# A change to a kernel

A Trainium2 kernel in Tile. Each change is traced through the code before it is run; then its result is given, and at the end why.

## The inputs

From the reference program:

~~~python
D_MODEL = 1024
BATCH = 1
SEQ = 1024
DEPTH = 1
CHUNK = 64
N_MIXERS = 2
SB_HEADS = 16
SB_HEAD_DIM = D_MODEL // SB_HEADS
Q_BLOCK = 128
LRU_WIDTH = D_MODEL
LRU_BLOCKS = 16
LRU_BLOCK_W = LRU_WIDTH // LRU_BLOCKS
LRU_C = 8.0
CONV_W = 4
D_FF = 2816
NORM_EPS = 1e-6
kernel_name = "macaron_stickbreak_rglru_hybrid"
_drawn_inputs = setup_inputs
def setup_inputs(seed: int = 0) -> dict:
    key = jax.random.key(seed)
    keys = iter(jax.random.split(key, 40))
    def normal(shape, scale):
        return jax.random.normal(next(keys), shape, jnp.float32) * scale
    def gain(n):
        return 1.0 + normal((n,), 0.02)
    def lam_init(n):
        a_c = jax.random.uniform(next(keys), (n,), jnp.float32, 0.9, 0.999)
        a = a_c ** (1.0 / LRU_C)
        return jnp.log(a) - jnp.log1p(-a)
    d, f, w = D_MODEL, D_FF, LRU_WIDTH
    p = {}
    p["x"] = normal((BATCH, SEQ, d), 1.0)
    p["l0_ff1_norm"] = gain(d)
    p["l0_ff1_w_in"] = normal((d, 2 * f), d ** -0.5)
    p["l0_ff1_w_out"] = normal((f, d), f ** -0.5)
    p["l0_mix_norm"] = gain(d)
    p["l0_sb_w_qkv"] = normal((d, 3 * SB_HEADS * SB_HEAD_DIM), d ** -0.5)
    p["l0_sb_q_norm"] = gain(SB_HEAD_DIM)
    p["l0_sb_k_norm"] = gain(SB_HEAD_DIM)
    p["l0_sb_w_o"] = normal((SB_HEADS * SB_HEAD_DIM, d), d ** -0.5)
    p["l0_ff2_norm"] = gain(d)
    p["l0_ff2_w_in"] = normal((d, 2 * f), d ** -0.5)
    p["l0_ff2_w_out"] = normal((f, d), f ** -0.5)
    p["l1_ff1_norm"] = gain(d)
    p["l1_ff1_w_in"] = normal((d, 2 * f), d ** -0.5)
    p["l1_ff1_w_out"] = normal((f, d), f ** -0.5)
    p["l1_mix_norm"] = gain(d)
    p["l1_lru_w_in"] = normal((d, 2 * w), d ** -0.5)
    p["l1_lru_conv_w"] = normal((CONV_W, w), CONV_W ** -0.5)
    p["l1_lru_conv_b"] = normal((w,), 0.01)
    p["l1_lru_w_r"] = normal((LRU_BLOCKS, LRU_BLOCK_W, LRU_BLOCK_W), LRU_BLOCK_W ** -0.5)
    p["l1_lru_b_r"] = normal((w,), 0.01)
    p["l1_lru_w_i"] = normal((LRU_BLOCKS, LRU_BLOCK_W, LRU_BLOCK_W), LRU_BLOCK_W ** -0.5)
    p["l1_lru_b_i"] = normal((w,), 0.01)
    p["l1_lru_lambda"] = lam_init(w)
    p["l1_lru_w_o"] = normal((w, d), w ** -0.5)
    p["l1_ff2_norm"] = gain(d)
    p["l1_ff2_w_in"] = normal((d, 2 * f), d ** -0.5)
    p["l1_ff2_w_out"] = normal((f, d), f ** -0.5)
    return p
def setup_inputs(seed=0):
    import zlib
    import numpy as np
    out = dict(_drawn_inputs(seed))
    spreads = {}
    factors = {'l0_ff1_norm': 5.878,
     'l0_mix_norm': 4.449,
     'l0_sb_q_norm': 8.0,
     'l0_sb_k_norm': 8.0,
     'l0_ff2_norm': 8.0}
    for name, (base, spread) in spreads.items():
        noise = np.random.default_rng([zlib.crc32(name.encode()), seed]).standard_normal(out[name].shape)
        drawn = base * np.exp(spread * noise) if base else spread * noise
        out[name] = __import__('jax').numpy.asarray(drawn.astype(out[name].dtype))
    for name, factor in factors.items():
        out[name] = (out[name] * factor).astype(out[name].dtype)
    return out
~~~

## The kernel

This version passes the check below. Lines that stand in the diff are not repeated here, as marked.

~~~python
from contextlib import ExitStack
import concourse.bass as bass
import concourse.tile as tile
from concourse import mybir
from concourse._compat import with_exitstack
from concourse.masks import make_identity
F32 = mybir.dt.float32
F32R = mybir.dt.float32r
I32 = mybir.dt.int32
AF = mybir.ActivationFunctionType
ALU = mybir.AluOpType
AX = mybir.AxisListType
PSUM = bass.MemoryType.PSUM
P = 128
T = 1024
D = 1024
F = 2816
H = 16
DH = 64
NT = T // P
KD = D // P
NJ = F // P
NP = H // 2
EPS = 1e-6
NHALF = 512
@with_exitstack
def macaron_kernel(ctx, tc, x, g1, w1_in, w1_out, gm, w_qkv, gq, gk, w_o, g2, w2_in, w2_out, out):
    nc = tc.nc
# ... lines 29 to 46 stand in the diff
        ha = pool.tile(shape, F32, name="rs_ha")
        u = pool.tile(shape, F32, name="rs_u")
        y = pool.tile(shape, F32, name="rs_y")
        dve.tensor_scalar(a, ss, inv_n, EPS, op0=ALU.mult, op1=ALU.add)
        dve.tensor_scalar(y.bitcast(I32), a.bitcast(I32), -0.5, -550020641.0, op0=ALU.mult, op1=ALU.add)
        dve.tensor_scalar(ha, a, 0.5, None, op0=ALU.mult)
        for _ in range(3):
            dve.tensor_tensor(u, y, ha, op=ALU.mult)
# ... lines 55 to 176 stand in the diff
                pv = ps[:, 2 * P :].rearrange("p (a b) -> p a b", b=DH)
                vh = vst[:, tb, 0:4:3, :]
# ... lines 179 to 330 stand in the diff
    arrays = {k: np.ascontiguousarray(v) for k, v in arrays.items()}
    nc = bacc.Bacc("TRN2", target_bir_lowering=False, num_devices=1)
    aps = {
        k: nc.dram_tensor(k, v.shape, mybir.dt.from_np(v.dtype), kind="ExternalInput").ap()
        for k, v in arrays.items()
    }
    aps["out"] = nc.dram_tensor("out", (T, D), F32, kind="ExternalOutput").ap()
    with tile.TileContext(nc) as tc:
        macaron_kernel(tc, **aps)
    r = run_bass_kernel_spmd(nc, [arrays], core_ids=[0])
    return np.ascontiguousarray(r.results[0]["out"][::-1])[None]
~~~

## The check

Each version is built for the chip and then run in the instruction-level simulator with its race detector on. The run must end, and the outputs must be finite and agree with the reference within bounds. A version can fail by a data race, a semaphore race, a deadlock, NaN or inf, wrong values, a read of memory that it has not written, or a refusal by the build. The simulator fills memory that was never written with NaN and refuses most reads of bytes that still belong to an earlier tile. Tile gives a tile its slot at its first write; tiles of one tag take their slots in the order in which the code first writes them, while other ready work may be reordered; a deadlock over slots is found when the kernel is built.

## Change 1, to the kernel above

~~~diff
--- before.py
+++ after.py
@@ -29,18 +29,24 @@
     act, dve, pool_e, pe, sp = nc.scalar, nc.vector, nc.gpsimd, nc.tensor, nc.sync
     cpool = ctx.enter_context(tc.tile_pool(name="cpool", bufs=1))
     dram = ctx.enter_context(tc.tile_pool(name="dram", bufs=1, space=bass.MemoryType.DRAM))
+    psum = ctx.enter_context(tc.tile_pool(name="psum", bufs=1, space=PSUM))
+    BANKS = {"bz": 3, "bq": 2, "bt": 2, "bo": 1}
+    ROUND = ("bq", "bq", "bt", "bt", "bo")
+    turn = [0]
+    def bank(tag):
+        return psum.tile([P, NHALF], F32, name=tag, bufs=BANKS[tag])
+    def any_bank():
+        turn[0] += 1
+        return bank(ROUND[turn[0] % len(ROUND)])
     ident = cpool.tile([P, P], F32, name="ident")
     make_identity(nc, ident)
-    gains = {}
-    for name, src in (("g1", g1), ("gm", gm), ("g2", g2), ("gq", gq), ("gk", gk)):
-        t = cpool.tile(list(src.shape), F32, name=name + "_sb")
-        sp.dma_start(t, src)
-        gains[name] = t
     xh = cpool.tile([P, KD, T], F32R, name="xh")
     xl = cpool.tile([P, KD, T], F32R, name="xl")
-    def split(raw, hi, lo):
+    x_keep = dram.tile([T, D], F32, name="x_keep")
+    o_keep = dram.tile([NP * P, T], F32, name="o_keep")
+    def split(raw, hi, lo, engine=None):
         act.activation(hi, raw, AF.Copy)
-        dve.tensor_tensor(lo, raw, hi.bitcast(F32), op=ALU.subtract)
+        (engine or dve).tensor_tensor(lo, raw, hi.bitcast(F32), op=ALU.subtract)
     def rsqrt(pool, ss, inv_n):
         shape = list(ss.shape)
         a = pool.tile(shape, F32, name="rs_a")
@@ -55,122 +61,138 @@
             dve.tensor_tensor(u, u, y, op=ALU.mult)
             dve.scalar_tensor_tensor(out=y, in0=u, scalar=1.5, in1=y, op0=ALU.subtract, op1=ALU.mult)
         return y
-    def norm(pool, ppool, x_sb, gain):
-        for half in range(2):
-            ss = pool.tile([P, 4], F32, name="ss")
-            for i in range(4):
-                junk = pool.tile([P, D], F32, name="junk")
-                act.activation(junk, x_sb[:, half * 4 + i, :], AF.Square, accum_out=ss[:, i : i + 1])
-            r = rsqrt(pool, ss, 1.0 / D)
-            xs = pool.tile([P, 4, D], F32, name="xs", bufs=1)
-            for i in range(4):
-                dve.tensor_scalar(xs[:, i, :], x_sb[:, half * 4 + i, :], r[:, i : i + 1], None, op0=ALU.mult)
-            for k in range(KD):
-                tp = ppool.tile([P, NHALF], F32, name="tp")
-                for i in range(4):
-                    pe.transpose(tp[:, i * P : (i + 1) * P], xs[:, i, k * P : (k + 1) * P], ident)
-                cols = slice(half * NHALF, (half + 1) * NHALF)
-                act.activation(xh[:, k, cols], tp, AF.Copy, scale=gain[:, k : k + 1])
-                dve.scalar_tensor_tensor(
-                    out=xl[:, k, cols], in0=tp, scalar=gain[:, k : k + 1],
-                    in1=xh[:, k, cols].bitcast(F32), op0=ALU.mult, op1=ALU.subtract,
-                )
-    def mm3(dst, pairs):
+    def load_gain(pool, g):
+        t = pool.tile([P, D], F32, name="gain", bufs=1)
+        sp.dma_start(t, g.broadcast_to([P, D]))
+        return t
+    def norm(pool, x_sb, tbs, gain):
+        n = len(tbs)
+        ss = pool.tile([P, n], F32, name="ss")
+        xs = []
+        for i, tb in enumerate(tbs):
+            t = pool.tile([P, D], F32, name="xs")
+            act.activation(t, x_sb[:, tb, :], AF.Square, accum_out=ss[:, i : i + 1])
+            xs.append(t)
+        r = rsqrt(pool, ss, 1.0 / D)
+        for i, tb in enumerate(tbs):
+            dve.scalar_tensor_tensor(
+                out=xs[i], in0=x_sb[:, tb, :], scalar=r[:, i : i + 1], in1=gain, op0=ALU.mult, op1=ALU.mult
+            )
+            for k0 in range(0, KD, 4):
+                tp = bank("bq")
+                for k in range(4):
+                    pe.transpose(tp[:, k * P : (k + 1) * P], xs[i][:, (k0 + k) * P : (k0 + k + 1) * P], ident)
+                dst = (slice(None), slice(k0, k0 + 4), slice(tb * P, (tb + 1) * P))
+                split(tp.rearrange("p (k c) -> p k c", c=P), xh[dst], xl[dst])
+    def mm3(dst, pairs, start=True, stop=True):
         n = len(pairs)
         for i, ((ah, al), (bh, bl)) in enumerate(pairs):
-            pe.matmul(dst, ah, bh, start=i == 0, stop=False)
+            pe.matmul(dst, ah, bh, start=start and i == 0, stop=False)
             pe.matmul(dst, ah, bl, start=False, stop=False)
-            pe.matmul(dst, al, bh, start=False, stop=i == n - 1)
-    def ffn(x_sb, w_in, w_out, done):
-        with ExitStack() as s:
-            wp = s.enter_context(tc.tile_pool(name="ffn_w", bufs=2))
-            hp = s.enter_context(tc.tile_pool(name="ffn_h", bufs=2))
-            pp = s.enter_context(tc.tile_pool(name="ffn_ps", bufs=4, space=PSUM))
-            raw_in = raw_out = None
-            for j in range(NJ):
-                if j % 2 == 0:
-                    raw_in = []
-                    for part in range(2):
-                        r = wp.tile([P, KD, 2 * P], F32, name="raw_in", bufs=3)
-                        c0 = part * F + j * P
-                        sp.dma_start(r, w_in[:, c0 : c0 + 2 * P].rearrange("(k p) c -> p k c", p=P))
-                        raw_in.append(r)
-                    raw_out = wp.tile([P, 2, D], F32, name="raw_out", bufs=1)
-                    sp.dma_start(raw_out, w_out[j * P : (j + 2) * P, :].rearrange("(j p) c -> p j c", p=P))
+            pe.matmul(dst, al, bh, start=False, stop=stop and i == n - 1)
+    HALVES = [slice(c * NHALF, (c + 1) * NHALF) for c in range(2)]
+    def raw_tile(wp):
+        return wp.tile([P, D], F32, name="raw", bufs=5)
+    def part_tile(wp):
+        return wp.tile([P, D], F32R, name="part", bufs=12)
+    def ffn_weights(wp, w_in, w_out, j):
+        res = []
+        for part in range(3):
+            r = raw_tile(wp)
+            if part < 2:
+                c0 = part * F + j * P
+                sp.dma_start(
+                    r.rearrange("p (k c) -> p k c", c=P), w_in[:, c0 : c0 + P].rearrange("(k p) c -> p k c", p=P)
+                )
+            else:
+                sp.dma_start(r, w_out[j * P : (j + 1) * P, :])
+            h_, l_ = part_tile(wp), part_tile(wp)
+            split(r, h_, l_)
+            res.append((h_, l_))
+        return res
+    def ffn(wp, hp, x_sb, w_in, w_out, done):
+        for j in range(NJ):
+            (gh, gl), (uh, ul), (oh, ol) = ffn_weights(wp, w_in, w_out, j)
+            hh = hp.tile([P, T], F32R, name="hh")
+            hl = hp.tile([P, T], F32R, name="hl")
+            for c in HALVES:
                 ps = []
-                for part in range(2):
-                    wh = wp.tile([P, KD, P], F32R, name=f"wh{part}")
-                    wl = wp.tile([P, KD, P], F32R, name=f"wl{part}")
-                    split(raw_in[part][:, :, (j % 2) * P : (j % 2 + 1) * P], wh, wl)
-                    t = pp.tile([P, T], F32, name="mm")
-                    for half in range(2):
-                        c = slice(half * NHALF, (half + 1) * NHALF)
-                        mm3(t[:, c], [((wh[:, k, :], wl[:, k, :]), (xh[:, k, c], xl[:, k, c])) for k in range(KD)])
+                for wh, wl in ((gh, gl), (uh, ul)):
+                    t = bank("bz")
+                    ks = [slice(k * P, (k + 1) * P) for k in range(KD)]
+                    mm3(t, [((wh[:, s], wl[:, s]), (xh[:, k, c], xl[:, k, c])) for k, s in enumerate(ks)])
                     ps.append(t)
-                woh = wp.tile([P, D], F32R, name="woh")
-                wol = wp.tile([P, D], F32R, name="wol")
-                split(raw_out[:, j % 2, :], woh, wol)
-                hs = hp.tile([P, T], F32, name="hs")
+                hs = hp.tile([P, NHALF], F32, name="hs")
                 act.activation(hs, ps[0], AF.Silu)
                 dve.tensor_tensor(hs, ps[1], hs, op=ALU.mult)
-                hh = hp.tile([P, T], F32R, name="hh")
-                hl = hp.tile([P, T], F32R, name="hl")
-                split(hs, hh, hl)
-                for tb in range(NT):
-                    o = pp.tile([P, D], F32, name="mm")
-                    tc_ = slice(tb * P, (tb + 1) * P)
-                    for half in range(2):
-                        c = slice(half * NHALF, (half + 1) * NHALF)
-                        mm3(o[:, c], [((hh[:, tc_], hl[:, tc_]), (woh[:, c], wol[:, c]))])
+                split(hs, hh[:, c], hl[:, c])
+            for tb in range(NT):
+                t = slice(tb * P, (tb + 1) * P)
+                for c in HALVES:
+                    o = any_bank()
+                    mm3(o, [((hh[:, t], hl[:, t]), (oh[:, c], ol[:, c]))])
                     dve.scalar_tensor_tensor(
-                        out=x_sb[:, tb, :], in0=o, scalar=0.5, in1=x_sb[:, tb, :], op0=ALU.mult, op1=ALU.add
+                        out=x_sb[:, tb, c], in0=o, scalar=0.5, in1=x_sb[:, tb, c], op0=ALU.mult, op1=ALU.add
                     )
-                    if j == NJ - 1 and done is not None:
-                        done(tb)
-    x_keep = dram.tile([T, D], F32, name="x_keep")
-    o_keep = dram.tile([NP * P, T], F32, name="o_keep")
-    with tc.tile_pool(name="xr", bufs=1) as xr:
-        x_sb = xr.tile([P, NT, D], F32, name="x_sb")
+                if j == NJ - 1:
+                    done(tb)
+    def rows(tb):
+        return slice(tb * P, (tb + 1) * P)
+    with (
+        tc.tile_pool(name="f1w", bufs=1) as wp,
+        tc.tile_pool(name="f1h", bufs=2) as hp,
+        tc.tile_pool(name="f1n", bufs=2) as np_,
+        tc.tile_pool(name="f1x", bufs=1) as xp,
+    ):
+        x_sb = xp.tile([P, NT, D], F32, name="x_sb")
         for tb in range(NT):
-            sp.dma_start(x_sb[:, tb, :], x[tb * P : (tb + 1) * P, :])
-        with tc.tile_pool(name="n1", bufs=2) as np_, tc.tile_pool(name="n1p", bufs=2, space=PSUM) as npp:
-            norm(np_, npp, x_sb, gains["g1"])
-        ffn(x_sb, w1_in, w1_out, lambda tb: sp.dma_start(x_keep[tb * P : (tb + 1) * P, :], x_sb[:, tb, :]))
-        with tc.tile_pool(name="n2", bufs=2) as np_, tc.tile_pool(name="n2p", bufs=2, space=PSUM) as npp:
-            norm(np_, npp, x_sb, gains["gm"])
-    with ExitStack() as s:
-        ep = s.enter_context(tc.tile_pool(name="at_c", bufs=1))
-        wp = s.enter_context(tc.tile_pool(name="at_w", bufs=2))
-        ap = s.enter_context(tc.tile_pool(name="at", bufs=2))
-        zp = s.enter_context(tc.tile_pool(name="at_z", bufs=2, space=PSUM))
-        qp = s.enter_context(tc.tile_pool(name="at_q", bufs=1, space=PSUM))
-        tp_ = s.enter_context(tc.tile_pool(name="at_t", bufs=2, space=PSUM))
-        op = s.enter_context(tc.tile_pool(name="at_o", bufs=1, space=PSUM))
-        first = ep.tile([P, T], F32, name="first")
+            sp.dma_start(x_sb[:, tb, :], x[rows(tb), :])
+        gain = load_gain(np_, g1)
+        for tb in range(0, NT, 2):
+            norm(np_, x_sb, (tb, tb + 1), gain)
+        gain_m = load_gain(np_, gm)
+        def done(tb):
+            sp.dma_start(x_keep[rows(tb), :], x_sb[:, tb, :])
+            if tb % 2:
+                norm(np_, x_sb, (tb - 1, tb), gain_m)
+        ffn(wp, hp, x_sb, w1_in, w1_out, done)
+    with (
+        tc.tile_pool(name="at_w", bufs=3) as wp,
+        tc.tile_pool(name="at_k", bufs=1) as kp,
+        tc.tile_pool(name="at_q", bufs=2) as ap,
+        tc.tile_pool(name="at_p", bufs=2) as zp,
+    ):
+        first = kp.tile([P, T], F32, name="first")
         pool_e.memset(first, 0.0)
         dve.tensor_copy(first[:, :P], ident)
-        for p in range(NP):
+        g_sb = []
+        for nm, src in (("gq", gq), ("gk", gk)):
+            t = kp.tile([P, 1], F32, name=nm + "_sb")
+            sp.dma_start(t, src)
+            g_sb.append(t)
+        def qkv_weights(p):
             wh, wl = [], []
-            for k2 in range(2):
-                raw = wp.tile([P, 4, 3, P], F32, name="raw_qkv", bufs=1)
-                for part in range(3):
-                    c0 = part * D + p * P
-                    sp.dma_start(
-                        raw[:, :, part, :],
-                        w_qkv[k2 * 4 * P : (k2 + 1) * 4 * P, c0 : c0 + P].rearrange("(k p) c -> p k c", p=P),
-                    )
+            for k0 in range(0, KD, 4):
                 h_ = wp.tile([P, 4, 3 * P], F32R, name="wqh")
                 l_ = wp.tile([P, 4, 3 * P], F32R, name="wql")
-                split(raw.rearrange("p k a c -> p k (a c)"), h_, l_)
+                for k in range(k0, k0 + 4, 2):
+                    raw = wp.tile([P, 2, 3, P], F32, name="raw_qkv")
+                    src = w_qkv[k * P : (k + 2) * P, :].rearrange("(k p) (a c) -> p k a c", p=P, a=3)
+                    for i in range(2):
+                        sp.dma_start(raw[:, i], src[:, i, :, p * P : (p + 1) * P])
+                    split(raw.rearrange("p k a c -> p k (a c)"), h_[:, k - k0 : k - k0 + 2], l_[:, k - k0 : k - k0 + 2], pool_e)
                 wh += [h_[:, k, :] for k in range(4)]
                 wl += [l_[:, k, :] for k in range(4)]
-            qk = ap.tile([P, NT, 4, DH], F32, name="qk", bufs=1)
-            vst = ap.tile([P, NT, 4, DH], F32R, name="vst")
+            return wh, wl
+        def qkv(p, state):
+            wh, wl = qkv_weights(p)
+            qk = state["qk"] = ap.tile([P, NT, 4, DH], F32, name="qk", bufs=1)
+            vst = state["v"] = ap.tile([P, NT, 4, DH], F32R, name="vst")
             ssq = ap.tile([P, NT, 4], F32, name="ssq")
             for tb in range(NT):
-                tc_ = slice(tb * P, (tb + 1) * P)
-                ps = qp.tile([P, 3 * P], F32, name="qkv")
-                mm3(ps, [((xh[:, k, tc_], xl[:, k, tc_]), (wh[k], wl[k])) for k in range(KD)])
+                ps = bank("bq")[:, : 3 * P]
+                t = rows(tb)
+                mm3(ps, [((xh[:, k, t], xl[:, k, t]), (wh[k], wl[k])) for k in range(KD)])
                 sq = ap.tile([P, 4, DH], F32, name="sq")
                 act.activation(qk[:, tb].rearrange("p a b -> p (a b)"), ps[:, : 2 * P], AF.Copy)
                 act.activation(sq.rearrange("p a b -> p (a b)"), ps[:, : 2 * P], AF.Square)
@@ -179,152 +201,171 @@
                 act.activation(vh, pv, AF.Copy)
                 dve.tensor_tensor(vst[:, tb, 1:3, :], pv, vh.bitcast(F32), op=ALU.subtract)
                 dve.tensor_reduce(out=ssq[:, tb, :], in_=sq, axis=AX.X, op=ALU.add)
-            r = rsqrt(ap, ssq.rearrange("p a b -> p (a b)"), 1.0 / DH)
-            qkf = qk.rearrange("p a b c -> p (a b) c")
-            dve.tensor_tensor(qkf, qkf, r.unsqueeze(2).to_broadcast([P, NT * 4, DH]), op=ALU.mult)
-            stack = {}
-            for which, g in ((0, "gq"), (1, "gk")):
-                nh = ap.tile([P, T], F32R, name="nat_h", bufs=1)
-                nl = ap.tile([P, T], F32R, name="nat_l", bufs=1)
+                if tb % 4 == 3:
+                    b4 = slice(tb - 3, tb + 1)
+                    r = rsqrt(ap, ssq[:, b4].rearrange("p a b -> p (a b)"), 1.0 / DH)
+                    qkf = qk[:, b4].rearrange("p a b c -> p (a b) c")
+                    pool_e.tensor_tensor(qkf, qkf, r.unsqueeze(2).to_broadcast([P, 16, DH]), op=ALU.mult)
+                yield
+            for hd in range(2):
+                prep(hd, state)
+                yield
+        def prep(hd, state):
+            qk = state["qk"]
+            q_s = ap.tile([P, T], F32R, name="q_s")
+            kh_s = ap.tile([P, T], F32R, name="kh_s")
+            kl_s = ap.tile([P, T], F32R, name="kl_s")
+            state[hd] = q_s, kh_s, kl_s
+            for which in range(2):
+                g = g_sb[which]
                 for half in range(2):
-                    tp = tp_.tile([P, NHALF], F32, name="tp")
+                    tp = bank("bq")
                     for i in range(4):
-                        tb = half * 4 + i
-                        pe.transpose(
-                            tp[:, i * P : (i + 1) * P],
-                            qk[:, tb, 2 * which : 2 * which + 2, :].rearrange("p a b -> p (a b)"), ident,
-                        )
-                    c = slice(half * NHALF, (half + 1) * NHALF)
-                    act.activation(nh[:, c], tp, AF.Copy, scale=gains[g])
+                        src = qk[:, half * 4 + i, 2 * which + hd, :].unsqueeze(1).to_broadcast([P, 2, DH])
+                        pe.transpose(tp[:, i * P : (i + 1) * P], src, ident)
+                    c = HALVES[half]
+                    hi = (q_s, kh_s)[which]
+                    act.activation(hi[:, c], tp, AF.Copy, scale=g)
+                    on = slice(DH, P) if which == 0 else slice(0, P)
+                    lo = (q_s, kl_s)[which]
                     dve.scalar_tensor_tensor(
-                        out=nl[:, c], in0=tp, scalar=gains[g], in1=nh[:, c].bitcast(F32),
+                        out=lo[on, c], in0=tp[on], scalar=g[on], in1=hi[on, c].bitcast(F32),
                         op0=ALU.mult, op1=ALU.subtract,
                     )
-                for hd in range(2):
-                    src = slice(hd * DH, (hd + 1) * DH)
-                    if which == 0:
-                        t = ap.tile([P, T], F32R, name="sq_q")
-                        sp.dma_start(t[0:DH, :].bitcast(F32), nh[src, :].bitcast(F32))
-                        sp.dma_start(t[DH:P, :].bitcast(F32), nl[src, :].bitcast(F32))
-                        stack["q", hd] = t
-                    else:
-                        for nm, n_ in (("kh", nh), ("kl", nl)):
-                            t = ap.tile([P, T], F32R, name="st_" + nm)
-                            sp.dma_start(t[0:DH, :].bitcast(F32), n_[src, :].bitcast(F32))
-                            sp.dma_start(t[DH:P, :].bitcast(F32), n_[src, :].bitcast(F32))
-                            stack[nm, hd] = t
-            o_pair = ap.tile([P, T], F32, name="o_pair", bufs=1)
+        def weights(state, hd, half, fill):
+            q_s, kh_s, kl_s = state[hd]
+            w = []
+            for tb in range(half * 4, half * 4 + 4):
+                L = T - tb * P
+                wt = zp.tile([P, L], F32, name=f"w{tb}", bufs=1)
+                om = zp.tile([P, T], F32, name="om")
+                q = q_s[:, rows(tb)]
+                if tb == 3:
+                    cuts = [(0, 384), (384, 256)]
+                else:
+                    cuts = [(c0, min(NHALF, L - c0)) for c0 in range(0, L, NHALF)]
+                for c0, n in cuts:
+                    z = bank("bz")
+                    s0, off = tb * P + c0, 0
+                    if n == P:
+                        s0, off = s0 - P, P
+                    pe.matmul(z[:, : off + n], q, kh_s[:, s0 : s0 + off + n], start=True, stop=False)
+                    pe.matmul(z[:, : off + n], q, kl_s[:, s0 : s0 + off + n], start=False, stop=True)
+                    act.activation(om[:, c0 : c0 + n], z[:, off : off + n], AF.Sigmoid, scale=-0.125)
+                    act.activation(wt[:, c0 : c0 + n], z[:, off : off + n], AF.Sigmoid, scale=0.125)
+                pool_e.memset(wt[:, 0:1], 0.0)
+                dve.tensor_tensor_scan(om[:, :L], om[:, :L], first[:, :L], initial=0.0, op0=ALU.mult, op1=ALU.max)
+                eng = pool_e if tb >= 4 else dve
+                eng.tensor_tensor(wt[:, 1:], wt[:, 1:], om[:, : L - 1], op=ALU.mult)
+                w.append(wt)
+                fill(tb)
+            return w
+        def values(state, hd, half, w, o_pair):
+            own = slice(hd * DH, (hd + 1) * DH)
+            other = slice((1 - hd) * DH, (2 - hd) * DH)
+            tb0 = half * 4
+            ot = bank("bo")
+            for sb in range(NT - 1, tb0 - 1, -1):
+                n_tb = min(4, sb - tb0 + 1)
+                n = n_tb * P
+                tp = bank("bt")
+                for i in range(n_tb):
+                    c = (sb - tb0 - i) * P
+                    pe.transpose(tp[:, i * P : (i + 1) * P], w[i][:, c : c + P], ident)
+                th = zp.tile([P, NHALF], F32R, name="th")
+                tl = zp.tile([P, NHALF], F32R, name="tl")
+                if n_tb == 1:
+                    pool_e.memset(th[:, P : 2 * P].bitcast(F32), 0.0)
+                    pool_e.memset(tl[:, P : 2 * P].bitcast(F32), 0.0)
+                split(tp[:, :n], th[:, :n], tl[:, :n])
+                n = max(n, 2 * P)
+                vv = state["v"][:, sb, 2 * hd : 2 * hd + 2, :].rearrange("p a b -> p (a b)")
+                pe.matmul(ot[:, :n], vv, th[:, :n], start=sb == NT - 1, stop=False)
+                pe.matmul(ot[:, :n], vv, tl[:, :n], start=False, stop=sb == tb0)
+            tmp = zp.tile([P, NHALF], F32, name="o_tmp", bufs=1)
+            act.activation(tmp[own, :], ot[other, :], AF.Copy)
+            dve.tensor_tensor(o_pair[own, HALVES[half]], ot[own, :], tmp[own, :], op=ALU.add)
+        states = [{} for _ in range(NP)]
+        steps = [qkv(p, states[p]) for p in range(NP)]
+        for _ in steps[0]:
+            pass
+        FILL = {0: 1, 1: 1, 2: 1, 4: 1}
+        late = None
+        for p in range(NP):
+            o_pair = zp.tile([P, T], F32, name="o_pair", bufs=1)
+            def fill(tb):
+                if p + 1 < NP:
+                    for _ in range(FILL.get(tb, 0)):
+                        next(steps[p + 1], None)
             for hd in range(2):
-                q_s, kh_s, kl_s = stack["q", hd], stack["kh", hd], stack["kl", hd]
-                own = slice(hd * DH, (hd + 1) * DH)
-                other = slice((1 - hd) * DH, (2 - hd) * DH)
                 for half in range(2):
-                    tb0 = half * 4
-                    w = {}
-                    for tb in range(tb0, tb0 + 4):
-                        L = T - tb * P
-                        z = zp.tile([P, T], F32, name="z")
-                        if L > NHALF:
-                            cuts = [(0, L // 2), (L // 2, L - L // 2)]
-                        else:
-                            cuts = [(0, L)]
-                        if tb in (0, 1, 2):
-                            cuts = [(0, NHALF), (NHALF, L - NHALF)]
-                        zo = 0
-                        if tb == 3:
-                            cuts, zo = [(0, 384), (384, 256)], 128
-                        if tb == 7:
-                            cuts, zo = [(-P, 256)], 256
-                        for c0, n in cuts:
-                            pz = z[:, zo + c0 : zo + c0 + n]
-                            s0 = tb * P + c0
-                            ql = q_s[:, tb * P : (tb + 1) * P]
-                            pe.matmul(pz, ql, kh_s[:, s0 : s0 + n], start=True, stop=False)
-                            pe.matmul(pz, ql, kl_s[:, s0 : s0 + n], start=False, stop=True)
-                        zz = z[:, zo : zo + L]
-                        wt = ap.tile([P, L], F32, name=f"w{tb}", bufs=1)
-                        om = ap.tile([P, T], F32, name="om")
-                        act.activation(om[:, :L], zz, AF.Sigmoid, scale=-0.125)
-                        act.activation(wt, zz, AF.Sigmoid, scale=0.125)
-                        pool_e.memset(wt[:, 0:1], 0.0)
-                        dve.tensor_tensor_scan(
-                            om[:, :L], om[:, :L], first[:, :L], initial=0.0, op0=ALU.mult, op1=ALU.max
-                        )
-                        dve.tensor_tensor(wt[:, 1:], wt[:, 1:], om[:, : L - 1], op=ALU.mult)
-                        w[tb] = wt
-                    ot = op.tile([P, NHALF], F32, name="ot")
-                    for sb in range(NT - 1, tb0 - 1, -1):
-                        n_tb = min(4, sb - tb0 + 1)
-                        n = n_tb * P
-                        tp = tp_.tile([P, NHALF], F32, name="tp")
-                        for i in range(n_tb):
-                            c = (sb - tb0 - i) * P
-                            pe.transpose(tp[:, i * P : (i + 1) * P], w[tb0 + i][:, c : c + P], ident)
-                        th = ap.tile([P, NHALF], F32R, name="th")
-                        tl = ap.tile([P, NHALF], F32R, name="tl")
-                        if n_tb == 1:
-                            pool_e.memset(th[:, P : 2 * P].bitcast(F32), 0.0)
-                            pool_e.memset(tl[:, P : 2 * P].bitcast(F32), 0.0)
-                        act.activation(th[:, :n], tp[:, :n], AF.Copy)
-                        dve.tensor_tensor(tl[:, :n], tp[:, :n], th[:, :n].bitcast(F32), op=ALU.subtract)
-                        n = max(n, 2 * P)
-                        vv = vst[:, sb, 2 * hd : 2 * hd + 2, :].rearrange("p a b -> p (a b)")
-                        pe.matmul(ot[:, :n], vv, th[:, :n], start=sb == NT - 1, stop=False)
-                        pe.matmul(ot[:, :n], vv, tl[:, :n], start=False, stop=sb == tb0)
-                    tmp = ap.tile([P, NHALF], F32, name="o_tmp", bufs=1)
-                    act.activation(tmp[own, :], ot[other, :], AF.Copy)
-                    dve.tensor_tensor(
-                        o_pair[own, half * NHALF : (half + 1) * NHALF], ot[own, :], tmp[own, :], op=ALU.add
-                    )
-            sp.dma_start(o_keep[p * P : (p + 1) * P, :], o_pair)
-    with tc.tile_pool(name="xr2", bufs=1) as xr:
-        x_sb = xr.tile([P, NT, D], F32, name="x_sb2")
-        for tb in range(NT):
-            sp.dma_start(x_sb[:, tb, :], x_keep[tb * P : (tb + 1) * P, :])
-        with (
-            tc.tile_pool(name="wo", bufs=1) as wp,
-            tc.tile_pool(name="wor", bufs=2) as rp,
-            tc.tile_pool(name="wops", bufs=3, space=PSUM) as pp,
-            tc.tile_pool(name="n3p", bufs=2, space=PSUM) as npp,
-        ):
-            woh = wp.tile([P, NP, D], F32R, name="woh8")
-            wol = wp.tile([P, NP, D], F32R, name="wol8")
-            for k in range(NP):
-                raw = rp.tile([P, D], F32, name="wo_raw")
-                sp.dma_start(raw, w_o[k * P : (k + 1) * P, :])
-                split(raw, woh[:, k, :], wol[:, k, :])
-                ro = rp.tile([P, T], F32, name="o_raw")
-                sp.dma_start(ro, o_keep[k * P : (k + 1) * P, :])
-                split(ro, xh[:, k, :], xl[:, k, :])
+                    w = weights(states[p], hd, half, fill)
+                    if late is not None:
+                        late()
+                    late = lambda a=(states[p], hd, half, w, o_pair): values(*a)
+            if p + 1 < NP:
+                for _ in steps[p + 1]:
+                    pass
+            late()
+            late = None
+            if p < NP - 1:
+                sp.dma_start(o_keep[rows(p), :], o_pair)
+            else:
+                split(o_pair, xh[:, p, :], xl[:, p, :])
+    with (
+        tc.tile_pool(name="f2w", bufs=1) as wp,
+        tc.tile_pool(name="f2h", bufs=2) as hp,
+        tc.tile_pool(name="f2n", bufs=2) as np_,
+        tc.tile_pool(name="f2x", bufs=1) as xp,
+    ):
+        x_sb = xp.tile([P, NT, D], F32, name="x_sb2")
+        gain = load_gain(np_, g2)
+        for c in HALVES:
+            wo = []
+            for k in range(0, NP, 2):
+                raw = raw_tile(wp)
+                sp.dma_start(
+                    raw.rearrange("p (k c) -> p k c", k=2),
+                    w_o[k * P : (k + 2) * P, c].rearrange("(k p) c -> p k c", p=P),
+                )
+                h_, l_ = part_tile(wp), part_tile(wp)
+                split(raw, h_, l_)
+                wo += [(h_[:, s], l_[:, s]) for s in HALVES]
+                if c is HALVES[0]:
+                    for i in range(k, min(k + 2, NP - 1)):
+                        ro = raw_tile(wp)
+                        sp.dma_start(ro, o_keep[rows(i), :])
+                        split(ro, xh[:, i, :], xl[:, i, :])
+            if c is HALVES[0]:
+                for tb in range(NT):
+                    sp.dma_start(x_sb[:, tb, :], x_keep[rows(tb), :])
             for tb in range(NT):
-                tc_ = slice(tb * P, (tb + 1) * P)
-                o = pp.tile([P, D], F32, name="wo_ps")
-                for half in range(2):
-                    c = slice(half * NHALF, (half + 1) * NHALF)
-                    mm3(o[:, c], [((xh[:, k, tc_], xl[:, k, tc_]), (woh[:, k, c], wol[:, k, c])) for k in range(NP)])
-                dve.tensor_tensor(x_sb[:, tb, :], o, x_sb[:, tb, :], op=ALU.add)
-        with tc.tile_pool(name="n3", bufs=2) as np_, tc.tile_pool(name="n3p", bufs=2, space=PSUM) as npp:
-            norm(np_, npp, x_sb, gains["g2"])
-        ffn(x_sb, w2_in, w2_out, lambda tb: sp.dma_start(out[tb * P : (tb + 1) * P, :], x_sb[:, tb, :]))
+                o = any_bank()
+                t = rows(tb)
+                mm3(o, [((xh[:, k, t], xl[:, k, t]), wo[k]) for k in range(NP)])
+                dve.tensor_tensor(x_sb[:, tb, c], o, x_sb[:, tb, c], op=ALU.add)
+                if c is HALVES[1] and tb % 2:
+                    norm(np_, x_sb, (tb - 1, tb), gain)
+        ffn(wp, hp, x_sb, w2_in, w2_out, lambda tb: sp.dma_start(out[rows(tb), :], x_sb[:, tb, :]))
 def kernel(**inputs):
     import numpy as np
     import concourse.bacc as bacc
     from concourse.bass_utils import run_bass_kernel_spmd
-    def cols(g):
-        return np.ascontiguousarray(np.asarray(g).reshape(-1, P).T)
+    def row(g):
+        return np.asarray(g).reshape(1, D)
     def twice(g):
         return np.ascontiguousarray(np.concatenate([g, g]).reshape(P, 1))
     arrays = {
         "x": np.ascontiguousarray(np.asarray(inputs["x"])[0, ::-1]),
-        "g1": cols(inputs["l0_ff1_norm"]),
+        "g1": row(inputs["l0_ff1_norm"]),
         "w1_in": inputs["l0_ff1_w_in"],
         "w1_out": inputs["l0_ff1_w_out"],
-        "gm": cols(inputs["l0_mix_norm"]),
+        "gm": row(inputs["l0_mix_norm"]),
         "w_qkv": inputs["l0_sb_w_qkv"],
         "gq": twice(inputs["l0_sb_q_norm"]),
         "gk": twice(inputs["l0_sb_k_norm"]),
         "w_o": inputs["l0_sb_w_o"],
-        "g2": cols(inputs["l0_ff2_norm"]),
+        "g2": row(inputs["l0_ff2_norm"]),
         "w2_in": inputs["l0_ff2_w_in"],
         "w2_out": inputs["l0_ff2_w_out"],
     }
~~~

### Trace

1. The hunks in order.
 - Setup: one PSUM pool with tags `bz` 3, `bq` 2, `bt` 2, `bo` 1. The `gains` tiles go, the DRAM tiles move up, and `split` gains an engine argument.
 - `norm`: gains become [P, D] rows, with `xs` tiles in pairs and banks from `bq`.
 - `ffn`: tags `raw` (5) and `part` (12), with half-width `hs` and outputs in `any_bank()`.
 - Phase 1: `done` now runs the second norm.
 - Attention: generator `qkv`, `prep` with a broadcast transpose, `weights`, delayed `values`, and elementwise work moved to `pool_e`.
 - Last phase: `w_o` by column halves, and `o_pair` of pair 7 split straight into `xh`.
 - Host: `row` replaces `cols`.

2. PSUM. `psum.tile([P, NHALF], F32)` is 2048 bytes, one bank. 3+2+2+1 = 8 banks, exactly what the Trainium skill's PSUM page gives. Every old PSUM pool is deleted. Each live tile owns its bank, so no two accumulation groups share one. `ot` takes the single `bo` and starts with n = 512 at `sb == NT - 1`; its later, narrower matmuls have start=False over columns already set. Closed.

3. SBUF in attention, bytes per partition.
 - cpool: 512 + 32768 + 32768 = 66048.
 - at_w: `wqh` and `wql` 6144·3·2 = 36864, `raw_qkv` 3072·3 = 9216, together 46080.
 - at_k: 4096 + 32 + 32 = 4160.
 - at_q: `qk` 8192, `vst` 16384, `ssq` 256, `sq` 2048, four `rs_` tags 512, three stacks 24576, together 51968.
 - at_p: `w0`..`w7` 18432, `om` 8192, `th` and `tl` 8192, `o_tmp` 2048, `o_pair` 4096, together 40960.
 
 The sum is 209216, against about 208 KiB usable, so about 3,600 bytes remain. It fits.

4. SBUF in the FFN phases: 66048 + raw 20480 + part 49152 + `hh`/`hl` 16384 + `hs` 4096 + `xs` 8192 + gain 4096 + small tiles under 1 KiB + `x_sb` 32768, about 202000. It fits.

5. `norm`. `act.activation(t, x_sb[:, tb, :], AF.Square, accum_out=...)` fills `xs[i]` with squares, and the DVE then overwrites it with x·r·gain. Two `xs` are live against bufs=2. Is `gain` (bufs=1) overwritten too early? `gain_m = load_gain(np_, gm)` follows all four first norms, so its DMA waits for their release. The host gives `row` shape (1, D), broadcast from a zero-step source; the DMA page allows a repeating source. The DVE subtract takes `tp` from PSUM and `hi` from SBUF, a single PSUM input.

6. Second norm inside the last FFN trip. At j = 21, `done(1)` writes `xh` columns 0..255. The gate and up matmuls of j = 21 stand earlier in the code, and the output matmuls read only `hh`, `hl`, `oh` and `ol`. `x_sb[:, 0:2]` is final for both halves by then. Closed.

7. FFN indices. `r[p, k, c]` holds w_in[kP+p, c0+c], and `wh[:, s]` picks block k. `part` takes 6 tiles per j, so 12 slots hold two trips. `hs` [P, 512] goes into `hh[:, c]`. `any_bank` gives each tile one write group and one DVE read. No tile waits on a later one.

8. QKV weights. `src[:, i, :, p * P : (p + 1) * P]` is [P, 3, 128], matching `raw[:, i]`. `k - k0` is 0 or 2, so the four blocks are all written. `pool_e` subtracts SBUF from SBUF, never PSUM. `ps = bank("bq")[:, : 3 * P]` makes the later `ps[:, 2 * P :]` 128 wide, as `pv` needs.

9. Fills by hand. `qkv` has 8 block yields and 2 `prep` yields. Per head, FILL gives tb 0, 1, 2 and 4, so 8 `next` calls per pair cover blocks 0..7. The drain runs `prep(0)` and `prep(1)` after every `weights` of pair p. Could the third `q_s` deadlock on bufs=2? Its readers, the matmuls in `weights(states[p], 0, ...)`, are already in the code, so it is released. `qk` (bufs=1) was last read by pair p's preps, before the first fill. `wqh` needs two of three slots, and the older pair's matmuls are all issued.

10. Delayed values. `weights(h0)` makes w0..w3 and `weights(h1)` makes w4..w7; then `late()` reads w0..w3 before the next head rewrites them. Then h1's values run after the next h0 weights, which use other tags. At the pair's end `late()` flushes and becomes None, so `vst` (bufs=2) never needs three. The default argument binds `o_pair`, and its next first write follows the DMA to `o_keep`.

11. `prep` content. The transpose of the doubled 64-wide source puts the head on partitions 0..63 and 64..127. ACT writes hi to all of `q_s`, and the DVE then turns rows 64..127 into tp·g − hi, in place and elementwise. `kh_s` and `kl_s` are full duplicates. The two matmuls give (qh+ql)(kh+kl). Gains are doubled by `twice`. All DVE operands start at partition 64, one quadrant. Is [P, 2, 64] with step 0 legal for `pe.transpose`? The SBUF page says later dims are plain element steps and an operand is a start address with step and count pairs, so the hardware form is expressible. What the builder asserts on rank is not printed; it stays a residual risk.

12. `weights` cuts: tb 0: 512+512; 1: 512+384; 2: 512+256; 3: 384+256; 4: 512; 5: 384; 6: 256; 7: 128. For tb 7, s0 = 768, off = 128, and 256 columns are in range; ACT reads `z[:, 128:256]`. `om` and `wt` are filled for all L. `pool_e` multiplies SBUF tiles only.

13. `values`: `w[i]` with c = (sb−tb0−i)·P is block sb of row tb0+i. With n_tb = 1, columns 128..255 of `th` and `tl` are zeroed before the 256-wide matmul.

14. Last phase. Halves of `h_` are blocks k and k+1, so `wo` has 8 entries. `part` needs 8, then 8 more. Four are free, and the rest wait on c = 0 matmuls earlier in the code. `min(k + 2, NP - 1)` loads o blocks 0..6, and block 7 comes from `split(o_pair, xh[:, p, :], ...)` after all of pair 7's QKV matmuls. The norm at c = 1 overwrites `xh` columns of tb−1 and tb only, after their last matmul.

15. Weighing. No fault was found in slots, banks, indices or coverage. The riskiest new access is the step-0 transpose source, closed for hardware by the plain step/count form; the stack reuse is closed by the drain `for _ in steps[p + 1]` standing after the weights. Residual doubt is a builder refusal. The forecast is a pass.

Verdict before the run: it passes the check (chance of passing: 84 in 100).

### Result

The version was refused by the build.

~~~text
AssertionError: matmul: the stationary operand (lhsT) lowers to [[2048, 128], [0, 2], [1, 64]], which must be a [K, M] pattern with exactly one free dimension (got 3 dims including the partition dim); slice or rearrange lhsT so its free dims merge (the compiler back end: "RHS AP can only have one free dimension")
  line 380, in kernel: macaron_kernel(tc, **aps)
  line 290, in macaron_kernel: for _ in steps[0]:
  line 211, in qkv: prep(hd, state)
  line 225, in prep: pe.transpose(tp[:, i * P : (i + 1) * P], src, ident)
~~~

## Trying a fix

The message refuses the stationary operand of `pe.transpose` in `prep`. Its `[2048, 128]` is the partition dim of `qk` (8·4·64 = 2048 elements a row), `[0, 2]` comes from `.unsqueeze(1).to_broadcast([P, 2, DH])`, and `[1, 64]` is one head. A step of 0 and a step of 1 cannot merge, so two free dims remain where exactly one is allowed. The change's new `src` line set this off; step 11 had left the builder's rule as a risk. A repair can give the PE 128 adjacent columns with the head twice. A DVE copy into a small SBUF tile supplies them and leaves the full-height transpose and the stack layout alone, without outputs at partition 64. The other printed transposes take plain slices of `xs[i]` and `w[i]`, so they need no repair.

~~~diff
--- before.py
+++ after.py
@@ -223,5 +223,7 @@
                     for i in range(4):
                         src = qk[:, half * 4 + i, 2 * which + hd, :].unsqueeze(1).to_broadcast([P, 2, DH])
-                        pe.transpose(tp[:, i * P : (i + 1) * P], src, ident)
+                        dup = ap.tile([P, 2, DH], F32, name="dup")
+                        dve.tensor_copy(dup, src)
+                        pe.transpose(tp[:, i * P : (i + 1) * P], dup.rearrange("p a b -> p (a b)"), ident)
                     c = HALVES[half]
                     hi = (q_s, kh_s)[which]
~~~

`dup` is dense, so its two free dims merge to one of 128 and the assertion is met. The broadcast is now a DVE source, a form that the passing kernel already uses. The tag takes 512·2 = 1024 bytes, which lifts attention from 209216 to 210240 of about 212,800. Each copy waits only on a transpose earlier in the code, so no deadlock arises. The main doubt is a fault later in the build or run that this refusal hid. Chance of passing: 85 in 100.

The patched version passed the check.

The pass confirms the cause: with `dup` as the source, the build accepts `prep` and the results hold; the patched version was not run on a chip. The patch cures the fault. It gives up transposing straight from `qk`, adding 32 DVE copies per pair and 1024 bytes. A copy waits not "only on a transpose": the `pool_e` scaling of `qk` must precede it too. Doubling each head once in `qkv` is another place.

## Why change 1 failed

A PE transpose is a matmul with the data as stationary operand, and the build takes that operand only as [K, M] with one free dimension. Two dims such as these, of counts 2 and 64 with an inner step of 1, merge only where the outer step equals the inner run, here 64. Before the change, `2 * which : 2 * which + 2` took two neighbouring heads, which lie 64 apart, so `.rearrange("p a b -> p (a b)")` gave one dense run.

On a chip. The build refuses this version, so no program exists and nothing reaches a chip.

The trace in hindsight. Step 11 went wrong. It asked whether `[P, 2, 64]` with step 0 is legal for `pe.transpose`, then took the general operand encoding of the Trainium skill's SBUF page as the answer and left the builder as "a residual risk". That encoding says what an access pattern can express, not what a stationary operand may be. The printed code gave a sign: the removed lines flattened the two-head slice before the transpose, whereas the new source cannot be flattened. The skill's TensorE page describes a weight load by a column count and a column step, which also points to one free dimension, without settling the rule.

Step 15 repeated the error by calling the source closed for hardware and still forecasting a pass. Step 11 is also wrong to say that all DVE operands start at partition 64: that holds for `q_s`, while the `kl_s` operands start at partition 0.

The 209216 bytes of step 3 hold on a recount, and the about 3,600 bytes left there have room for `dup` in the patched version.

To carry over. When a change alters the source of a PE transpose or the lhsT of a matmul, write its lowered [step, count] list and check that the free dims merge into one; a step-0 duplicate over a longer inner run does not.
